# A change to a kernel

A Trainium2 kernel in Tile. Each change is traced through the code before it is run; then its result is given, and at the end why.

## The inputs

From the reference program:

~~~python
D_MODEL = 2048
BATCH = 1
SEQ = 256
DEPTH = 2
SGU_CHUNK = 128
SGU_GROUPS = 8
SGU_HEAD = 128
SGU_WIDTH = SGU_GROUPS * SGU_HEAD
MLA_HEADS = 8
MLA_Q_RANK = 512
MLA_KV_RANK = 512
MLA_NOPE = 128
MLA_ROPE = 64
MLA_V = 128
ROPE_THETA = 10000.0
ATTN_BLOCK = 128
HYB_IN = 2 * SGU_WIDTH + MLA_Q_RANK + MLA_KV_RANK + MLA_ROPE
HYB_MIX = SGU_WIDTH + MLA_HEADS * MLA_V
SSM_INNER = 2 * D_MODEL
SSM_HEAD_DIM = 64
SSM_HEADS = SSM_INNER // SSM_HEAD_DIM
SSM_GROUPS = 8
SSM_STATE = 128
SSM_CONV = 5
SSM_CHUNK = 256
SSM_CONV_CH = SSM_INNER + 2 * SSM_GROUPS * SSM_STATE
SSM_IN = SSM_INNER + SSM_CONV_CH + 2 * SSM_HEADS
FFN_HIDDEN = 4 * D_MODEL
N_EVEN = (DEPTH + 1) // 2
N_ODD = DEPTH // 2
EPS = 1e-6
kernel_name = 'hybrid_gmlp_mla_mamba2_adaln_encoder'
_first_inputs = setup_inputs
~~~

The reference program's inputs, by name, type and shape:

~~~text
x: float32 [1, 256, 2048]
c: float32 [1, 2048]
positions: int32 [1, 256]
ada_w: float32 [2, 2048, 12288]
ada_b: float32 [2, 12288]
norm_mix_g: float32 [2, 2048]
norm_ffn_g: float32 [2, 2048]
ffn_w1: float32 [2, 2048, 8192]
ffn_w2: float32 [2, 8192, 2048]
hyb_w_in: float32 [1, 2048, 3136]
sgu_norm_g: float32 [1, 1024]
sgu_w: float32 [1, 8, 128, 128]
sgu_b: float32 [1, 8, 128]
mla_q_norm_g: float32 [1, 512]
mla_kv_norm_g: float32 [1, 512]
mla_w_uq: float32 [1, 512, 1536]
mla_w_ukv: float32 [1, 512, 2048]
hyb_w_out: float32 [1, 2048, 2048]
ssm_w_in: float32 [1, 2048, 10368]
ssm_conv_w: float32 [1, 5, 6144]
ssm_conv_b: float32 [1, 6144]
ssm_dt_bias: float32 [1, 2, 64]
ssm_a_log: float32 [1, 2, 64]
ssm_d: float32 [1, 64]
ssm_norm_g: float32 [1, 4096]
ssm_w_out: float32 [1, 4096, 2048]
final_norm_g: float32 [2048]
~~~

## The kernel

This version passes the check below. Parts that the changes do not touch are left out, as marked.

~~~python
import math
from contextlib import ExitStack
import concourse.bass as bass
import concourse.tile as tile
from concourse import mybir
from concourse._compat import with_exitstack
F32 = mybir.dt.float32
F32R = mybir.dt.float32r
I32 = mybir.dt.int32
AF = mybir.ActivationFunctionType
ALU = mybir.AluOpType
AX = mybir.AxisListType
P = 128
S = 256
D = 2048
HALF = D // 2
KT = D // P
EPS = 1e-6
HEADS = 8
SCALE = (128 + 64) ** -0.5
GELU_C = math.sqrt(2.0 / math.pi)
PC = {}
# ... lines 23 to 30 left out
NPRM = _o
CC = {"ident": (0, 128), "rot": (128, 256), "invf": (256, 257), "tf": (257, 769), "tb": (769, 1281)}
NCST = 1281
SH1, SC1, G1, SH2, SC2, G2 = range(6)
ON_PE = (0, G1)
BY_TILE = ((0, SC1), (0, SH1), *((l, j) for l in range(2) for j in (SC2, SH2, G2)))
# ... lines 37 to 56 left out
):
    nc = tc.nc
    keep = ctx.enter_context(tc.tile_pool(name="keep", bufs=1))
    acts = {"A": ctx.enter_context(tc.tile_pool(name="actA", bufs=16))}
    wp = ctx.enter_context(tc.tile_pool(name="wp", bufs=3))
    ev = ctx.enter_context(tc.tile_pool(name="ev", bufs=9))
    pso = ctx.enter_context(tc.tile_pool(name="pso", bufs=4, space=bass.MemoryType.PSUM))
    ps1 = ctx.enter_context(tc.tile_pool(name="ps1", bufs=1, space=bass.MemoryType.PSUM))
    psm = ctx.enter_context(tc.tile_pool(name="psm", bufs=3, space=bass.MemoryType.PSUM))
    dram = ctx.enter_context(tc.tile_pool(name="dram", bufs=1, space=bass.MemoryType.DRAM))
    def sc(dt=F32):
        return ev.tile([P, S], dt, name="s")
    def bank():
        return psm.tile([P, 2 * S], F32, name="m")
    def pair():
        return acts["B"].tile([P, 2, S], F32, name="B")
    def flat(a):
        return a.rearrange("p a t -> p (a t)")
    cT = keep.tile([P, KT], F32, name="cT")
    nc.sync.dma_start(cT, cT_d)
    cst = keep.tile([P, 257], F32, name="cst")
# ... lines 78 to 81 left out
    x = keep.tile([P, KT, S], F32, name="x")
    for i in range(4):
        nc.sync.dma_start(x[:, 4 * i:4 * i + 4, :], xT[:, 4 * i:4 * i + 4, :])
    prm = keep.tile([P, NPRM], F32, name="prm")
# ... lines 86 to 90 left out
    def pr(name, i=None, n=1):
        a, b = PC[name]
        return prm[:, a:b] if i is None else prm[:, a + i:a + i + n]
    avg = {}
    for n in (D, 512):
        avg[n] = keep.tile([P, P], F32, name=f"avg{n}")
        nc.vector.memset(avg[n], 1.0 / n)
    epsc = keep.tile([P, 2], F32, name="epsc")
# ... lines 99 to 101 left out
    nc.scalar.activation(condT := keep.tile([P, KT], F32, name="condT"), cT, AF.Tanh, scale=0.5)
    nc.vector.scalar_tensor_tensor(condT, condT, 1.0, cT, op0=ALU.add, op1=ALU.mult)
    nc.vector.tensor_scalar(condT, condT, 0.5, None, op0=ALU.mult)
    def spread_cond(pool):
        cond = pool.tile([P, D], F32, name="cond")
        nc.gpsimd.dma_start(cond, cr_d[0].partition_broadcast(P))
        for i in range(4):
            v = cond[:, i * 512:(i + 1) * 512]
            pc = bank()
            nc.scalar.activation(pc, v, AF.Tanh, scale=0.5)
            nc.vector.scalar_tensor_tensor(v, pc, 1.0, v, op0=ALU.add, op1=ALU.mult)
        return cond
# ... lines 114 to 118 left out
    def more(*pools):
        for name, r in rings.items():
            r[1:] = [(wp, 3)] + [(pool, n[name]) for pool, n in pools if n.get(name)]
        stream["look"] = sum(n for _, n in rings["whi"][1:]) - 1
    def slot(name, width, dt=F32):
        i, pools = rings[name][0], rings[name][1:]
        rings[name][0] += 1
        i %= sum(n for _, n in pools)
        for pool, n in pools:
            if i < n:
                return pool.tile([P, width], dt, name=name, bufs=n)
            i -= n
    more()
    def load(src):
        raw = slot("raw", D)
        nc.sync.dma_start(raw, src)
        return raw
# ... lines 136 to 149 left out
    def chunk():
        stream["used"] += 1
        return 2 * stream["used"] - 2
    def cut(w, a, n):
        st = stream
        i = w + a // HALF
        while len(st["halves"]) <= i + st["look"] and (st["cur"] or st["next"] < len(st["src"])):
            next_half()
        hi, lo = st["halves"][i]
        a %= HALF
        return hi[:, a:a + n], lo[:, a:a + n]
    def mm(o, w, s, act, first, last, clear=True):
        hi, lo = cut(w, s * P, P)
        if o.shape[-1] == S:
            for n, (a, b) in enumerate(((hi, 0), (hi, 1), (lo, 0))):
                nc.tensor.matmul(
                    o, a, act[:, b, :], start=clear and first and n == 0, stop=last and n == 2,
                    skip_group_check=True,
                )
            return
        nc.tensor.matmul(o, hi, flat(act), start=first, stop=False, skip_group_check=True)
        nc.tensor.matmul(o[:, :S], lo, act[:, 0, :], start=False, stop=last, skip_group_check=True)
    def acc_tile():
        return pso.tile([P, 2 * S], F32, name="o")
    def spare_bank():
        return ps1.tile([P, 2 * S], F32, name="p1")
    def gemm(hl, single=False):
        o = acc_tile()
        if single:
            o = o[:, :S]
        n = len(hl)
        for k in range(n):
            if k % KT == 0:
                w = chunk()
            mm(o, w, k % KT, hl[k], k == 0, k == n - 1)
        return o
    def gemm4(hl, n=None, spare=True, feed=None, hook=None, single=False):
        os = [spare_bank() if spare and m == 0 else acc_tile() for m in range(4)]
        if single:
            os = [o[:, :S] for o in os]
        n = n or len(hl)
        for k in range(n):
            if feed is not None:
                feed(k)
            if k % 4 == 0:
                w = chunk()
            for m in range(4):
                mm(os[m], w, (k % 4) * 4 + m, hl[k], k == 0, k == n - 1)
            if hook is not None:
                hook(k)
        return os
    def gemm16(hl, feed):
        banks = [spare_bank()] + [acc_tile() for _ in range(4)] + [bank() for _ in range(3)]
        os = [b[:, i * S:(i + 1) * S] for b in banks for i in range(2)]
        for k in range(KT):
            feed(k)
            w = chunk()
            for m in range(16):
                mm(os[m], w, m, hl[k], k == 0, k == KT - 1, m % 2 == 0)
        return os
    def total(o, bias=None, scale=None, out=None):
        if o.shape[-1] == S:
            r = sc() if out is None else out
            if bias is not None:
                nc.scalar.activation(r, o, AF.Identity, bias=bias)
            elif scale is not None:
                nc.scalar.activation(r, o, AF.Copy, scale=scale)
            else:
                nc.scalar.copy(r, o)
            return r
        b = sc()
        if bias is not None:
            nc.scalar.activation(b, o[:, S:], AF.Identity, bias=bias)
        elif scale is not None:
            nc.scalar.activation(b, o[:, S:], AF.Copy, scale=scale)
        else:
            nc.scalar.copy(b, o[:, S:])
        r = sc() if out is None else out
        if scale is not None:
            nc.vector.scalar_tensor_tensor(r, o[:, :S], scale, b, op0=ALU.mult, op1=ALU.add)
        else:
            nc.vector.tensor_tensor(r, o[:, :S], b, op=ALU.add)
        return r
    def split_into(hl, a):
        nc.scalar.copy(hl[:, 0, :], a)
        nc.vector.tensor_tensor(hl[:, 1, :], a, hl[:, 0, :].bitcast(F32), op=ALU.subtract)
        return hl
    def split(a, tag, pool=None):
        return split_into((pool or acts[tag]).tile([P, 2, S], F32R, name=tag), a)
    mod = {(l, j): keep.tile([P, KT], F32, name=f"mod{l}{j}") for l in range(2) for j in range(6)}
# ... lines 240 to 268 left out
    def ada_sum(l, j, t, raw):
        m = mod[l, j]
        ins = nc.vector.scalar_tensor_tensor(
            raw, raw, 0.5, state["cond"], op0=ALU.mult, op1=ALU.mult, accum_out=m[:, t:t + 1]
        )
        if state["pin"]:
            state["pin"] -= 1
            tc.keep_in_program_order(ins)
        if t == KT - 1 and (l, j) not in BY_TILE:
            t0 = KT // 2 if (l, j) == ON_PE else 0
            nc.vector.tensor_tensor(m[:, t0:], m[:, t0:], pr("adab", (l * 6 + j) * KT + t0, KT - t0), op=ALU.add)
    def ada_queue(js, over, skip=0):
        state["todo"] += js
        state["rate"] = len(state["todo"]) / over
        state["due"] = -skip * state["rate"]
    def ada_units():
        state["due"] += state["rate"]
        while state["due"] >= 1.0 and state["todo"]:
            state["due"] -= 1.0
            ada_unit(*state["todo"].pop(0))
    def ada_held():
        held, state["hold"] = state["hold"] or [], None
        for u in held:
            ada_sum(*u)
    def ada_flush():
        while state["todo"]:
            ada_unit(*state["todo"].pop(0))
    def units(*js):
        return [(l, j, t) for l, j in js for t in range(KT)]
    def gains(l, name, j):
        g = keep.tile([P, KT], F32, name=f"gs{l}{name}")
        nc.vector.scalar_tensor_tensor(g, mod[l, j], 1.0, pr(name), op0=ALU.add, op1=ALU.mult)
        return g
    def sumsq(a, acc, first):
        if first:
            nc.scalar.activation(acc, a, AF.Square)
            return
        sq = sc()
        nc.scalar.activation(sq, a, AF.Square)
        nc.vector.tensor_tensor(acc, acc, sq, op=ALU.add)
    def tables():
        tc.keep_in_program_order(nc.scalar.preload_act_table_set("natural_log_exp_and_others"))
    def rsqrts(rs, vs, eps):
        for r, v in zip(rs, vs):
            nc.scalar.activation(r, v, AF.Ln, bias=eps)
        for r in rs:
            nc.scalar.activation(r, r, AF.Exp, scale=-0.5)
        for r, v in zip(rs, vs):
            t = sc()[:, :r.shape[-1]]
            nc.vector.scalar_tensor_tensor(t, v, eps, r, op0=ALU.add, op1=ALU.mult)
            nc.vector.scalar_tensor_tensor(t, t, -0.5, r, op0=ALU.mult, op1=ALU.mult)
            nc.vector.scalar_tensor_tensor(r, t, 1.5, r, op0=ALU.add, op1=ALU.mult)
    def colmean(parts, n):
        ms = bank()[:, :S]
        for i, a in enumerate(parts):
            nc.tensor.matmul(ms, avg[n], a, start=i == 0, stop=i == len(parts) - 1, skip_group_check=True)
        return ms
    def rms(parts, n):
        r = ev.tile([P, S], F32, name="rstd", bufs=1)
        rsqrts([r], [colmean(parts, n)], eps1)
        return r
    def xstats():
        return keep.tile([P, 2, S], F32, name="xacc", tag="xacc", bufs=1)
    def xstat(acc, t):
        if t == KT - 1:
            tc.keep_in_program_order(nc.vector.tensor_tensor(acc[:, 1, :], x[:, t, :], x[:, t, :], op=ALU.mult))
        else:
            sumsq(x[:, t, :], acc[:, 0, :], t == 0)
    def h_tile(t, r, gs, sh, fast=False):
        n = sc()
        nc.vector.tensor_tensor(n, x[:, t, :], r, op=ALU.mult)
        h = acts["A"].tile([P, 2, S], F32R, name="A")
        if fast:
            nc.scalar.activation(h[:, 0, :], n, AF.Identity, bias=sh, scale=gs)
            nc.vector.tensor_scalar(n, n, gs, sh, op0=ALU.mult, op1=ALU.add)
            nc.vector.tensor_tensor(h[:, 1, :], n, h[:, 0, :].bitcast(F32), op=ALU.subtract)
            return h
        nc.scalar.activation(n, n, AF.Identity, bias=sh, scale=gs)
        return split_into(h, n)
    def feeder(acc, cols):
        r = rms([acc[:, 0, :], acc[:, 1, :]], D)
        state["pin"] = 3
        hl = []
        def feed(k):
            if k == 1:
                ada_held()
            while len(hl) < min(k + 4, KT):
                t = len(hl)
                hl.append(h_tile(t, r, *cols(t), t < 2))
        return hl, feed
    def need(l, j, t):
        if (l, j, t) in state["todo"]:
            state["todo"].remove((l, j, t))
            ada_unit(l, j, t)
    def bias(l, j, t):
        i = (l * 6 + j) * KT + t
        return pr("adab")[:, i:i + 1]
    def by_tile(l, name, jc, jh, t):
        need(l, jc, t)
        need(l, jh, t)
        gs, sh = mod[l, jc][:, t:t + 1], mod[l, jh][:, t:t + 1]
        nc.vector.scalar_tensor_tensor(gs, gs, bias(l, jc, t), pr(name, t), op0=ALU.add, op1=ALU.mult)
        nc.vector.tensor_tensor(sh, sh, bias(l, jh, t), op=ALU.add)
        return gs, sh
    def columns(gs, sh):
        return lambda t: (gs[:, t:t + 1], sh[:, t:t + 1])
    def add_x(t, o, g):
        for i in range(o.shape[-1] // S):
            nc.vector.scalar_tensor_tensor(
                x[:, t, :], o[:, i * S:(i + 1) * S], g[:, t:t + 1], x[:, t, :], op0=ALU.mult, op1=ALU.add
            )
    def ffn(l, hl, feed, acc, rest, over, then=None, extra=(), done=lambda: None):
        g2 = mod[l, G2]
        with ExitStack() as es:
            fp = es.enter_context(tc.tile_pool(name="fp", bufs=1))
            b2 = None
            more(*extra, (fp, dict(raw=1, whi=1, wlo=1)))
            for half in range(2):
                hid = []
                def f1(o):
                    t = total(o)
                    nc.vector.scalar_tensor_tensor(t, t, 0.0, t, op0=ALU.max, op1=ALU.mult)
                    hid.append(split(t, "B") if len(hid) < 16 else split(t, "B2", b2))
                os = []
                if half == 0:
                    os = gemm16(hl, feed)
                    done()
                    more((fp, dict(raw=1, whi=1, wlo=1)))
                    b2 = es.enter_context(tc.tile_pool(name="b2", reuse_waits="tile", bufs=16))
                    ada_queue(units((l, G2)) + rest, over)
                for o in os:
                    f1(o)
                for m in range(len(os), 32):
                    f1(gemm(hl))
                for m in range(KT):
                    if half == 0:
                        need(l, G2, m)
                        nc.vector.tensor_tensor(g2[:, m:m + 1], g2[:, m:m + 1], bias(l, G2, m), op=ALU.add)
                    if half == 1 and m == KT - 1:
                        tables()
                        more()
                    add_x(m, gemm(hid, half == 1 and m == KT - 1), g2)
                    if half == 1:
                        xstat(acc, m)
                        if then is not None:
                            then(m)
    def rotary(cos, sin, pi_):
        ang = sc()
        k = sc()
        nc.vector.tensor_copy(ang, pi_)
        nc.vector.tensor_scalar(ang, ang, invf, None, op0=ALU.mult)
        magic = 1.5 * 2.0 ** 23
        nc.vector.tensor_scalar(k, ang, 1.0 / (2.0 * math.pi), magic, op0=ALU.mult, op1=ALU.add)
        nc.vector.tensor_scalar(k, k, magic, None, op0=ALU.subtract)
        rest, e = 2.0 * math.pi, 5
        for i in range(4):
            part = math.floor(rest * 2.0 ** e) / 2.0 ** e if i < 3 else rest
            nc.vector.scalar_tensor_tensor(ang, k, -part, ang, op0=ALU.mult, op1=ALU.add)
            rest -= part
            e += 8
        lim = 3.1415925
        nc.vector.tensor_scalar(k, ang, lim, -lim, op0=ALU.min, op1=ALU.max)
        nc.scalar.activation(sin, k, AF.Sin)
        nc.vector.tensor_scalar(ang, ang, math.pi / 2, None, op0=ALU.add)
        nc.vector.tensor_scalar(k, ang, math.pi, None, op0=ALU.is_gt)
        nc.vector.scalar_tensor_tensor(ang, k, -2.0 * math.pi, ang, op0=ALU.mult, op1=ALU.add)
        nc.vector.tensor_scalar(k, ang, lim, -lim, op0=ALU.min, op1=ALU.max)
        nc.scalar.activation(cos, k, AF.Sin)
    def start(cos, sin, first, pool):
        with tc.tile_pool(name="sp", reuse_waits="tile", bufs=1) as sp:
            more((pool, dict(raw=3)), (sp, dict(raw=4)))
            pairs = []
            for i in range(8):
                sq = sp.tile([P, 2, S], F32, name="sq", bufs=3) if i else sp.tile([P, 2, S], F32, name="sq0")
# ... lines 443 to 448 left out
            def feed(k):
                while len(hl) < min(k + 2, KT):
                    t = len(hl)
                    gs, sh = by_tile(0, "mix0", SC1, SH1, t)
                    n = sp.tile([P, S], F32, name="h32", bufs=4)
                    nc.vector.tensor_tensor(n, x[:, t, :], r, op=ALU.mult)
                    nc.scalar.activation(n, n, AF.Identity, bias=sh, scale=gs)
                    h32.append(n)
                    hl.append(split(n, "A"))
            pi_ = sp.tile([P, S], I32, name="pi", bufs=1)
# ... lines 459 to 461 left out
            for kt in range(KT):
                feed(kt)
                if kt == 4:
                    rotary(cos, sin, pi_)
# ... lines 466 to 470 left out
                for ch in range(2):
                    for tt in range(2):
                        nc.tensor.matmul(
                            ov[tt][ch], h32[kt][:, tt * P:(tt + 1) * P], w[:, ch * 512:(ch + 1) * 512],
                            start=kt == 0, stop=kt == KT - 1, skip_group_check=True,
                        )
                if kt == KT - 1:
# ... lines 478 to 480 left out
                for m in range(8):
                    nc.tensor.matmul(
                        oq[m], w[:, (8 + m) * P:(9 + m) * P], h32[kt],
                        start=kt == 0 and m % 2 == 0, stop=kt == KT - 1, skip_group_check=True,
                    )
        return hl, ov, oq
    def hybrid(acc, pool):
        cos = pool.tile([P, S], F32, name="cos")
        sin = pool.tile([P, S], F32, name="sin")
# ... lines 490 to 498 left out
        hl, ov, oq = start(cos, sin, first, pool)
        acts["B"] = ctx.enter_context(tc.tile_pool(name="actB", reuse_waits="tile", bufs=16))
        state["rate"] = 1.0
        with ExitStack() as es:
            hp = es.enter_context(tc.tile_pool(name="hp", reuse_waits="tile", bufs=1))
            ht = es.enter_context(tc.tile_pool(name="ht", reuse_waits="tile", bufs=2))
            g1 = mod[0, G1]
            def t512():
                return ht.tile([P, 2, S], F32, name="t512", bufs=3)
            state["rows"] = t512
            accq = hp.tile([P, S], F32, name="accq")
            acck = hp.tile([P, S], F32, name="acck")
            def latent(o, t, a, name):
                r = o
                sumsq(r, a, t == 0)
                hlt = acts["B"].tile([P, 2, S], F32R, name="B")
                g = pr(name, t)
                nc.scalar.activation(hlt[:, 0, :], r, AF.Copy, scale=g)
                nc.vector.scalar_tensor_tensor(
                    hlt[:, 1, :], r, g, hlt[:, 0, :].bitcast(F32), op0=ALU.mult, op1=ALU.subtract
                )
                return hlt
            qlat = [latent(oq[t], t, accq, "qn") for t in range(4)]
            klat = [latent(oq[4 + t], t, acck, "kvn") for t in range(4)]
            wst = [flat(pair()) for _ in range(2)]
            bst = [flat(pair()) for _ in range(2)]
            for i in range(2):
                nc.gpsimd.dma_start(wst[i], wsT[:, i * 512:(i + 1) * 512])
                nc.gpsimd.dma_start(bst[i], bs[i * 512:(i + 1) * 512].partition_broadcast(P))
            vg = [[flat(pair()) for _ in range(2)] for _ in range(2)]
            for tt in range(2):
                for ch in range(2):
                    nc.scalar.copy(vg[tt][ch], ov[tt][ch])
            def rope(dst, q):
                rq = bank()[:, :S]
                nc.tensor.matmul(rq, rot, q, start=True, stop=True)
                t = sc()
                nc.vector.tensor_tensor(t, rq, sin, op=ALU.mult)
                nc.vector.tensor_tensor(dst, q, cos, op=ALU.mult)
                nc.vector.tensor_tensor(dst, dst, t, op=ALU.add)
            def gelu2(dst, src, n):
                a = sc() if n == S else flat(t512())
                nc.scalar.activation(a, src, AF.Square, scale=math.sqrt(0.044715))
                nc.vector.scalar_tensor_tensor(a, a, 1.0, src, op0=ALU.add, op1=ALU.mult)
                nc.scalar.activation(a, a, AF.Tanh, scale=GELU_C)
                nc.vector.scalar_tensor_tensor(dst, a, 1.0, src, op0=ALU.add, op1=ALU.mult)
            mv = hp.tile([P, 2, 2], F32, name="mv")
            rv = hp.tile([P, 2], F32, name="rv")
            sts = [hp.tile([P, 2, 6], F32, name=f"st{tt}") for tt in range(2)]
            def v_gelu(tt, ch):
                gelu2(vg[tt][ch], vg[tt][ch], 512)
                nc.vector.bn_stats(sts[tt][:, ch, :], vg[tt][ch])
                if ch == 1:
                    nc.vector.bn_aggr(mv[:, tt, :], sts[tt])
            rq, rk = accq, acck
            rkc = hp.tile([P, 2], F32, name="rkc")
            def norms():
                pm = bank()
                nc.tensor.matmul(pm[:, 0:S], avg[512], accq, start=True, stop=True)
                nc.tensor.matmul(pm[:, S:], avg[512], acck, start=True, stop=True)
                pk = bank()
                for tt in range(2):
                    nc.tensor.matmul(
                        pk[:, tt:tt + 1], acck[:, tt * P:(tt + 1) * P], avg[512][:, 0:1], start=True, stop=True
                    )
                rsqrts([rq, rk, rkc], [pm[:, 0:S], pm[:, S:], pk[:, 0:2]], eps1)
                rsqrts([rv], [mv[:, :, 1]], epsc[:, 1:2])
            def v_norm(tt, ch):
                nc.vector.tensor_scalar(
                    vg[tt][ch], vg[tt][ch], mv[:, tt, 0:1], rv[:, tt:tt + 1], op0=ALU.subtract, op1=ALU.mult
                )
            ug = []
            for g in range(8):
                if g < 4:
                    v_gelu(g // 2, g % 2)
                elif g == 6:
                    norms()
                u = total(gemm(hl, True))
                t = hp.tile([P, S], F32, name=f"u{g}")
                gelu2(t, u, S)
                ug.append(t)
            for i in range(4):
                v_norm(i // 2, i % 2)
            kpe = total(gemm(hl, True))
            kr = sc()
            rope(kr, kpe)
            kAB = hp.tile([P, 2, S], F32, name="kAB")
            nc.gpsimd.memset(kAB, 0.0)
            nc.scalar.copy(kAB[0:64, 0, :], kr[0:64])
            nc.scalar.copy(kAB[64:128, 1, :], kr[64:128])
            qn, qr, kn = [], [], []
            slots = []
            def half_a():
                if not slots:
                    t = acts["A"].tile([P, 2, S], F32, name="A")
                    slots.extend([t[:, 0, :], t[:, 1, :]])
                return slots.pop(0)
            def low_rank(lat):
                w = chunk()
                for i in range(4):
                    o = acc_tile()
                    o = o[:, :S]
                    for kt in range(4):
                        hi, lo = cut(w, (i * 4 + kt) * P, P)
                        for n, (a, b) in enumerate(((hi, 0), (hi, 1), (lo, 0))):
                            nc.tensor.matmul(
                                o, a, lat[kt][:, b, :], start=kt == 0 and n == 0, stop=kt == 3 and n == 2,
                                skip_group_check=True,
                            )
                    yield o
            mixed = []
            def gate_tile(g):
                pm = bank()[:, :S]
                s = slice((g % 4) * P, (g % 4 + 1) * P)
                for tt in range(2):
                    nc.tensor.matmul(
                        pm[:, tt * P:(tt + 1) * P], vg[tt][g // 4][:, s], wst[g // 4][:, s], start=True, stop=True
                    )
                t = sc()
                nc.vector.scalar_tensor_tensor(
                    t.rearrange("p (a i) -> p a i", a=2), pm.rearrange("p (a i) -> p a i", a=2), pr("sgu", g),
                    bst[g // 4][:, s][:, None, :].to_broadcast([P, 2, P]), op0=ALU.mult, op1=ALU.add,
                )
                nc.vector.scalar_tensor_tensor(ug[g], t, 0.5, ug[g], op0=ALU.mult, op1=ALU.mult)
            state["rate"] = 0.4
            for j in range(3):
                for i, o in enumerate(low_rank(qlat)):
                    m = 4 * j + i
                    q = half_a()
                    if m < 8:
                        nc.vector.tensor_tensor(q, o, rq, op=ALU.mult)
                        qn.append(q)
                    else:
                        r = sc()
                        nc.vector.tensor_tensor(r, o, rq, op=ALU.mult)
                        rope(q, r)
                        qr.append(q)
            for j in range(2):
                for i, o in enumerate(low_rank(klat)):
                    q = half_a()
                    nc.vector.tensor_tensor(q, o, rk, op=ALU.mult)
# ... lines 640 to 642 left out
            for ch in range(2):
                w = chunk()
                ov = [acc_tile(), acc_tile()]
                for kt in range(4):
                    hi, lo = cut(w, kt * 512, 512)
                    for tt in range(2):
                        s = slice(tt * P, (tt + 1) * P)
                        for n, (a, b) in enumerate(((0, hi), (0, lo), (1, hi))):
                            nc.tensor.matmul(
                                ov[tt], klat[kt][:, a, s], b,
                                start=kt == 0 and n == 0, stop=kt == 3 and n == 2, skip_group_check=True,
                            )
                for tt in range(2):
                    va[tt, ch] = flat(acts["A"].tile([P, 2, S], F32, name="A"))
                    nc.scalar.activation(va[tt, ch], ov[tt], AF.Copy, scale=rkc[:, tt:tt + 1])
            mixed += [split(t, "B") for t in ug]
            def head_scores(h):
                s = bank()
                sv = s.rearrange("p (a t) -> p a t", a=2)
                for qt in range(2):
                    c = slice(qt * P, (qt + 1) * P)
                    nc.tensor.matmul(sv[:, qt, :], qn[h][:, c], kn[h], start=True, stop=False, skip_group_check=True)
                    nc.tensor.matmul(
                        sv[:, qt, :], qr[h // 2][:, c], kAB[:, h % 2, :], start=False, stop=True, skip_group_check=True
                    )
                mx = ht.tile([P, 2], F32, name="mx")
                nc.vector.tensor_reduce(mx, sv, axis=AX.X, op=ALU.max)
                nc.vector.tensor_scalar(mx, mx, -SCALE, None, op0=ALU.mult)
                p = t512()
                sm = ht.tile([P, 2], F32, name="sm")
                for qt in range(2):
                    nc.scalar.activation(
                        p[:, qt, :], sv[:, qt, :], AF.Exp, bias=mx[:, qt:qt + 1], scale=SCALE, accum_out=sm[:, qt:qt + 1]
                    )
                nc.vector.reciprocal(sm, sm)
                for qt in range(2):
                    nc.scalar.activation(p[:, qt, :], p[:, qt, :], AF.Copy, scale=sm[:, qt:qt + 1])
                return p
            def head_out(h, p):
                pt = bank().rearrange("p (a t) -> p a t", a=2)
                for qt in range(2):
                    for kt in range(2):
                        nc.tensor.transpose(pt[:, kt, qt * P:(qt + 1) * P], p[:, qt, kt * P:(kt + 1) * P], ident)
                ps = t512()
                nc.scalar.copy(ps, pt)
                o = bank()[:, :S]
                for kt in range(2):
# ... lines 690 to 701 left out
            state["rate"] = 0.75
            os = gemm4(mixed, spare=False, single=True)
            for m in range(KT):
                if m == KT - 1:
                    tables()
                if m == 13:
                    state["hold"] = []
                add_x(m, os[m] if m < 4 else gemm(mixed, True), g1)
                xstat(acc, m)
    def mamba(hl, feed):
        y2 = [None] * 32
        with ExitStack() as es:
            mp = es.enter_context(tc.tile_pool(name="mp", reuse_waits="tile", bufs=1))
            mt = es.enter_context(tc.tile_pool(name="mt", reuse_waits="tile", bufs=2))
            more((mp, dict(whi=1, wlo=1)))
            tri = [pair() for _ in range(2)]
            for d in range(2):
                nc.gpsimd.dma_start(flat(tri[d]), cst_d[:, 257 + d * 512:769 + d * 512])
            hcw = mp.tile([P, 240], F32, name="hcw")
            nc.scalar.mul(hcw, pr("cw"), 0.5)
            hcb = mp.tile([P, 48], F32, name="hcb")
            nc.scalar.mul(hcb, pr("cb"), 0.5)
            xps = [mp.tile([P, S + 4], F32, name=f"xp{i}") for i in range(3)]
            for xp in xps:
                nc.gpsimd.memset(xp, 0.0)
            cnt = [0]
            def conv_silu(o, ch, dst):
                xp = xps[cnt[0] % 3]
                cnt[0] += 1
                total(o, out=xp[:, 2:2 + S])
                v = sc()
                nc.scalar.activation(
                    v, xp[:, 0:S], AF.Identity, bias=hcb[:, ch:ch + 1], scale=hcw[:, ch * 5:ch * 5 + 1]
                )
                for i in range(1, 5):
                    nc.vector.scalar_tensor_tensor(
                        v, xp[:, i:i + S], hcw[:, ch * 5 + i:ch * 5 + i + 1], v, op0=ALU.mult, op1=ALU.add
                    )
                th = sc()
                nc.scalar.activation(th, v, AF.Tanh)
                nc.vector.scalar_tensor_tensor(dst, th, 1.0, v, op0=ALU.add, op1=ALU.mult)
            cumD = dram.tile([P, S], F32, name="cumD")
            dtT = mp.tile([P, 2, P], F32, name="dtT")
            cumT = mp.tile([P, 2, P], F32, name="cumT")
            def decay(o):
                dx = total(o, bias=pr("dtb"))
                e, s, s2, q = sc(), sc(), sc(), sc()
                both = pair()
                dt, dA = both[:, 0, :], both[:, 1, :]
                nc.vector.scalar_tensor_tensor(e, dx, -1.0, dx, op0=ALU.mult, op1=ALU.max)
                nc.scalar.activation(e, e, AF.Exp, scale=-1.0)
                nc.vector.tensor_scalar(s, e, 2.0, None, op0=ALU.add)
                nc.vector.reciprocal(s, s)
                nc.vector.tensor_tensor(s, s, e, op=ALU.mult)
                nc.vector.tensor_tensor(s2, s, s, op=ALU.mult)
                nc.vector.tensor_scalar(q, s2, 2.0 / 17, None, op0=ALU.mult)
                for n in (15, 13, 11, 9, 7, 5, 3):
                    nc.vector.scalar_tensor_tensor(q, q, 2.0 / n, s2, op0=ALU.add, op1=ALU.mult)
                nc.vector.scalar_tensor_tensor(q, q, 2.0, s, op0=ALU.add, op1=ALU.mult)
                nc.vector.scalar_tensor_tensor(dt, dx, 0.0, q, op0=ALU.max, op1=ALU.add)
                ea = mt.tile([P, 1], F32, name="ea", bufs=1)
                nc.scalar.activation(ea, pr("alog"), AF.Exp)
                nc.vector.tensor_scalar(dA, dt, ea, -1.0, op0=ALU.mult, op1=ALU.mult)
                return dt, dA
            def sums(dt, dA):
                pt = bank()
                for i, src in enumerate((dt, dA)):
                    for tt in range(2):
                        nc.tensor.transpose(
                            pt[:, (i * 2 + tt) * P:(i * 2 + tt + 1) * P], src[:, tt * P:(tt + 1) * P], ident
                        )
                dAT = sc().rearrange("p (a t) -> p a t", a=2)
                nc.scalar.copy(flat(dtT), pt[:, :S])
                nc.scalar.copy(flat(dAT), pt[:, S:])
                pc = bank()
                for d in range(2):
                    for tt in range(2):
                        nc.tensor.matmul(
                            pc[:, d * S:(d + 1) * S], dAT[:, tt, :], tri[d][:, tt, :],
                            start=tt == 0, stop=tt == 1, skip_group_check=True,
                        )
                cum = pair()[:, 0, :]
                nc.scalar.copy(cum[0:64], pc[0:64, 0:S])
                nc.scalar.copy(cum[64:128], pc[64:128, S:])
                nc.gpsimd.dma_start(cumD, cum)
                return cum
            def turn(cum):
                pn = bank()
                for tt in range(2):
                    nc.tensor.transpose(pn[:, tt * P:(tt + 1) * P], cum[:, tt * P:(tt + 1) * P], ident)
                nc.scalar.copy(flat(cumT), pn[:, :S])
            later = []
            step = [0]
            def after(n, fn, *a):
                later.append((step[0] + n, fn, a))
            def tick(n):
                step[0] = n
                due = [t for t in later if t[0] <= n]
                later[:] = [t for t in later if t[0] > n]
                for _, fn, a in due:
                    fn(*a)
            ysqs = []
            class Group:
                def __init__(self, g):
                    self.g = g
                    self.xs = [None] * 4
                    self.zt = [None] * 4
                    self.ws = {}
                    self.cu = [None] * 4
                    n = 10 * g
                    plan = [(3, self.products)] + [(5 + t, self.x_tokens, t) for t in range(4)]
                    plan += [(9 + t, self.y_tile, t) for t in range(4)]
                    plan += [(i if g else max(i, 5), self.weights, k // 2, k % 2) for k, i in enumerate((5, 6, 7, 8, 9, 10, 10, 11))]
                    plan += [(i, self.load_cu, t) for t, i in enumerate((3, 4, 7, 9))]
                    later.extend((n + i, fn, a) for i, fn, *a in plan)
                def load_cu(self, t):
                    h0 = self.g * 8 + t * 2
                    self.cu[t] = mt.tile([P, 2, 2, S], F32, name="cu", bufs=2)
                    nc.gpsimd.dma_start(
                        self.cu[t], cumD.rearrange("(d h) t -> d h t", d=2)[:, h0:h0 + 2, :].partition_broadcast(P)
                    )
                def b_tile(self, o):
                    self.bT = mt.tile([P, S], F32, name="bT", bufs=1)
                    conv_silu(o, 32 + self.g, self.bT)
                def c_tile(self, o):
                    self.cT = mt.tile([P, S], F32, name="cT", bufs=1)
                    conv_silu(o, 40 + self.g, self.cT)
                def products(self):
                    pc = bank()
                    for tt in range(2):
                        nc.tensor.matmul(
                            pc[:, tt * S:(tt + 1) * S], self.bT[:, tt * P:(tt + 1) * P], self.cT, start=True, stop=True
                        )
                    cb = self.cb = mt.tile([P, 2, 384], F32, name="cb", bufs=1)
                    nc.scalar.copy(cb[:, 0, 0:256], pc[:, 0:256])
                    nc.scalar.copy(cb[:, 1, 128:384], pc[:, 256:512])
                    def side(dst, src, sign):
                        nc.gpsimd.affine_select(
                            dst, src, pattern=[[sign, P]], compare_op=ALU.is_ge, fill=0.0, base=0,
                            channel_multiplier=-sign,
                        )
                    side(cb[:, 0, 256:384], cb[:, 0, 0:128], -1)
                    side(cb[:, 0, 0:128], cb[:, 0, 0:128], 1)
                    side(cb[:, 1, 0:128], cb[:, 1, 256:384], 1)
                    side(cb[:, 1, 256:384], cb[:, 1, 256:384], -1)
                def x_tile(self, t, o):
                    xt = self.xs[t] = mt.tile([P, S], F32, name="xs", bufs=4)
                    conv_silu(o, self.g * 4 + t, xt)
                def x_tokens(self, t):
                    if t == 0:
                        self.xT = mt.tile([P, 2, 512], F32, name="xT", bufs=1)
                    px = bank()
                    for tt in range(2):
                        nc.tensor.transpose(px[:, tt * P:(tt + 1) * P], self.xs[t][:, tt * P:(tt + 1) * P], ident)
                    nc.scalar.copy(
                        self.xT[:, :, t * P:(t + 1) * P], px[:, :S].rearrange("p (a q) -> p a q", a=2)
                    )
                def weights(self, t, hh):
                    h = self.g * 8 + t * 2 + hh
                    w = self.ws[t, hh] = mt.tile([P, 2, 384], F32, name="ww", bufs=4)
                    for tt in range(2):
                        fi = slice(0, 256) if tt == 0 else slice(128, 256)
                        bi = slice(0, 128) if tt == 0 else slice(0, 256)
                        nf = fi.stop - fi.start
                        nc.scalar.activation(
                            w[:, tt, 0:nf], self.cu[t][:, 0, hh, fi], AF.Relu, bias=cumT[:, tt, h:h + 1], scale=-1.0
                        )
                        nc.scalar.activation(
                            w[:, tt, nf:384], self.cu[t][:, 1, hh, bi], AF.Relu,
                            bias=cumT[:, tt, 64 + h:65 + h], scale=-1.0,
                        )
                    nc.scalar.activation(w, w, AF.Exp, scale=-1.0)
                    for tt, cut_ in enumerate((256, 128)):
                        for d, (c0, c1) in enumerate(((0, cut_), (cut_, 384))):
                            nc.vector.scalar_tensor_tensor(
                                w[:, tt, c0:c1], w[:, tt, c0:c1], dtT[:, tt, d * 64 + h:d * 64 + h + 1],
                                self.cb[:, tt, c0:c1], op0=ALU.mult, op1=ALU.mult,
                            )
                    nc.vector.tensor_tensor(w[:, :, 0:P], w[:, :, 0:P], w[:, :, 256:384], op=ALU.add)
                def z_tile(self, t, o):
                    z = total(o, scale=0.5)
                    zt = self.zt[t] = mt.tile([P, S], F32, name="zt", bufs=3)
                    nc.scalar.activation(zt, z, AF.Tanh)
                    nc.vector.scalar_tensor_tensor(zt, zt, 1.0, z, op0=ALU.add, op1=ALU.mult)
                def y_tile(self, t):
                    j = self.g * 4 + t
                    py = spare_bank()
                    for n, (tt, i0, i1, w0) in enumerate(((0, 0, 256, 0), (1, 128, 256, 0), (1, 0, 128, 128))):
                        for hh in range(2):
                            c0 = t * P + hh * 64
                            nc.tensor.matmul(
                                py[hh * 64:(hh + 1) * 64, i0:i1], self.xT[:, tt, c0:c0 + 64],
                                self.ws[t, hh][:, tt, w0:w0 + i1 - i0], start=n == 0, stop=n == 2, skip_group_check=True,
                            )
                    if j % 2 == 0:
                        Group.ybuf = pair()
                    y = y2[j] = Group.ybuf[:, j % 2, :]
                    nc.vector.scalar_tensor_tensor(
                        y, self.xs[t], pr("d", j), py[:, :S], op0=ALU.mult, op1=ALU.add
                    )
                    nc.vector.tensor_tensor(y, y, self.zt[t], op=ALU.mult)
                    if t == 0:
                        ysqs.append(mt.tile([P, S], F32, name="ysq", bufs=4))
                    sumsq(y, ysqs[-1], t == 0)
                    if j in (7, 15, 23):
                        after(2, self.norms, j // 4 - 1)
                        for i in range(8):
                            after(3 + i, self.scale_y, j - 7 + i)
                @staticmethod
                def norms(g0):
                    m = bank()
                    ms = [m[:, n * S:(n + 1) * S] for n in range(2)]
                    for n in range(2):
                        nc.tensor.matmul(ms[n], avg[512], ysqs[g0 + n], start=True, stop=True)
                    rsqrts(ysqs[g0:g0 + 2], ms, eps1)
                @staticmethod
                def scale_y(j):
                    nc.vector.scalar_tensor_tensor(
                        y2[j], y2[j], pr("sn", j), ysqs[j // 4], op0=ALU.mult, op1=ALU.mult
                    )
            os = gemm4(hl, KT, feed=feed, single=True)
            dt, dA = decay(os[0])
            for g in range(8):
                gr = Group(g)
                tiles_ = [gr.b_tile, gr.c_tile] + [lambda o, t=t: gr.x_tile(t, o) for t in range(4)]
                tiles_ += [lambda o, t=t: gr.z_tile(t, o) for t in range(4)]
                for i, fn in enumerate(tiles_):
                    if g == 7 and i == 8:
                        more()
                    o = os[1 + i] if g == 0 and i < 3 else gemm(hl, True)
                    if g == 0 and i == 2:
                        cum = sums(dt, dA)
                    if g == 0 and i == 5:
                        turn(cum)
                    if g > 0 or i >= 4:
                        tick(10 * g + i)
                    fn(o)
            ya = [split(y2[j], "A") for j in range(16)]
            tables()
            while later:
                tick(step[0] + 1)
            Group.norms(6)
        def rest(k):
            j = 16 + k
            if j < 32:
                if j >= 24:
                    Group.scale_y(j)
                ya.append(split(y2[j], "B") if j < 31 else split_into(last, y2[j]))
        return ya, rest
    def mamba_out(ya, rest, acc, pool):
        with tc.tile_pool(name="op", reuse_waits="tile", bufs=1) as op:
            def hook(k):
                rest(k)
                if k == 6:
                    more((op, dict(raw=2)))
            os = gemm4(ya, 32, hook=hook)
            for m in range(KT):
                if m == 4:
                    state["cond"] = spread_cond(pool)
                    ada_queue(units((1, SH2)), 20)
                if m == KT - 1:
                    tables()
                    more()
                add_x(m, os[m] if m < 4 else gemm(ya, m == KT - 1), mod[1, G1])
                xstat(acc, m)
            ada_flush()
    acc = xstats()
    last = keep.tile([P, 2, S], F32R, name="last")
    with tc.tile_pool(name="c1", bufs=1, side="right") as c1:
        state["cond"] = spread_cond(c1)
        cx_stack = ExitStack()
        cx = cx_stack.enter_context(tc.tile_pool(name="cx", bufs=1, reuse_waits="tile", side="right"))
        hybrid(acc, cx)
        ada_queue([], 16)
        hl, feed = feeder(acc, lambda t: by_tile(0, "ffn0", SC2, SH2, t))
        acc = xstats()
        ffn(0, hl, feed, acc, units((1, SC1), (1, SH1), (1, G1), (1, SC2)), 108, extra=((cx, dict(raw=3)),), done=cx_stack.close)
        ada_flush()
    hl, feed = feeder(acc, columns(gains(1, "mix1", SC1), mod[1, SH1]))
    acc = xstats()
    ya, rest = mamba(hl, feed)
    c2 = ctx.enter_context(tc.tile_pool(name="c2", reuse_waits="tile", bufs=1))
    mamba_out(ya, rest, acc, c2)
    hl, feed = feeder(acc, lambda t: by_tile(1, "ffn1", SC2, SH2, t))
    acc = xstats()
    ffn(1, hl, feed, acc, [], 30, lambda m: nc.scalar.activation(x[:, m, :], x[:, m, :], AF.Copy, scale=pr("fin", m)))
    r = rms([acc[:, 0, :], acc[:, 1, :]], D)
    for i, j in ((0, 1), (1, 4), (4, 8), (8, 12), (12, 16)):
        v = x[:, i:j, :]
        nc.vector.tensor_tensor(v, v, r[:, None, :].to_broadcast([P, j - i, S]), op=ALU.mult)
        nc.sync.dma_start(out[:, i:j, :], v)
_ORDER = ["xT", "cT", "cr", "pos", "prm", "cst", "wsT", "bs", "ada", "w_st", "w_hyb", "w_f1", "w_f2", "w_ssm", "w_so"]
def _layout(inp):
# ... lines 995 to 997 left out
    def cols(v):
        return np.asarray(v).reshape(-1, P).T
    def tiles(w):
        k, n = w.shape
        return w.reshape(k // P, P, n // P, P).transpose(2, 1, 0, 3)
    def first4(w):
        t = tiles(w[:, :512])
        t = t.reshape(4, P, -1, 4, P)
        return t.transpose(2, 1, 3, 0, 4).reshape(-1, P, KT * P)
    def first16(w):
        return w[:, :D].reshape(-1, P, D)
    def wide(w):
        k = w.shape[0]
        return w.reshape(k // 512, 4, P, 512).transpose(0, 2, 1, 3).reshape(k // 512, P, D)
    def deep(w):
        t = tiles(w)
        n = t.shape[0]
        return t.reshape(n, P, 2, KT * P).transpose(0, 2, 1, 3).reshape(2 * n, P, KT * P)
    flat = lambda t: t.reshape(t.shape[0], P, -1)
    a = {}
    a["xT"] = inp["x"][0].T.reshape(KT, P, S).transpose(1, 0, 2)
# ... lines 1019 to 1031 left out
    for m in range(P):
        if m % 64 < 32:
            rot[m + 32, m] = -1.0
        else:
            rot[m - 32, m] = 1.0
    half = 32
# ... lines 1038 to 1041 left out
    a["cst"] = np.concatenate([np.eye(P, dtype=f32), rot, np.tile(invf, 4)[:, None], tf, tb], axis=1)
    a["wsT"] = inp["sgu_w"][0].transpose(2, 0, 1).reshape(P, 8 * P)
    a["bs"] = inp["sgu_b"][0].reshape(-1)
    ada = inp["ada_w"].transpose(0, 2, 1).reshape(192, P, D).copy()
    l, j = ON_PE
    ada[(l * 6 + j) * KT:(l * 6 + j) * KT + KT // 2] = (
# ... lines 1048 to 1055 left out
    def small(wm):
        t = tiles(wm)
        return t.reshape(t.shape[0] // 4, 4, P, 4, P).transpose(0, 2, 1, 3, 4).reshape(-1, P, D)
# ... lines 1059 to 1061 left out
    a["w_hyb"] = np.concatenate([
        flat(tiles(u)), flat(tiles(np.concatenate([kp, kp], axis=1))),
        small(uq), small(ukv[:, :, :128].reshape(512, 1024)), wide(uv[:, :512]), wide(uv[:, 512:]),
        first4(wo), flat(tiles(wo[:, 512:])),
    ])
    a["w_f1"] = np.stack([
        np.concatenate([first16(w1), flat(tiles(w1[:, D:]))]) for w1 in inp["ffn_w1"]
    ])
    a["w_f2"] = np.stack([
# ... lines 1071 to 1077 left out
    w = np.concatenate([dt] + order, axis=1)
    a["w_ssm"] = np.concatenate([first4(w), flat(tiles(w[:, 512:]))])
    wo = inp["ssm_w_out"][0]
    a["w_so"] = np.concatenate([first4(wo), deep(wo[:, 512:])])
    return a
def kernel(**inputs):
# ... lines 1084 to 1089 left out
    for name in _ORDER:
        a = _np.ascontiguousarray(laid[name])
        arrays[f"in_{name}_dram"] = a
        args.append(nc.dram_tensor(f"in_{name}_dram", a.shape, mybir.dt.from_np(a.dtype), kind="ExternalInput").ap())
    args.append(nc.dram_tensor("out_0_dram", (P, KT, S), F32, kind="ExternalOutput").ap())
# ... lines 1095 to 1100 left out
~~~

## The check

Each version is built for the chip and then run in the instruction-level simulator with its race detector on. The run must end, and the outputs must be finite and agree with the reference within bounds. A version can fail by a data race, a semaphore race, a deadlock, NaN or inf, wrong values, a read of memory that it has not written, or a refusal by the build. The simulator fills memory that was never written with NaN and refuses most reads of bytes that still belong to an earlier tile. Tile gives a tile its slot at its first write; tiles of one tag take their slots in the order in which the code first writes them, while other ready work may be reordered; a deadlock over slots is found when the kernel is built.

## Change 1, to the kernel above

~~~diff
--- before.py
+++ after.py
@@ -742,7 +742,8 @@
                 nc.vector.scalar_tensor_tensor(dst, th, 1.0, v, op0=ALU.add, op1=ALU.mult)
             cumD = dram.tile([P, S], F32, name="cumD")
             dtT = mp.tile([P, 2, P], F32, name="dtT")
-            cumT = mp.tile([P, 2, P], F32, name="cumT")
+            lnT = mp.tile([P, 2, P], F32, name="lnT")
+            lnM = mp.tile([P, 64], F32, name="lnM")
             def decay(o):
                 dx = total(o, bias=pr("dtb"))
                 e, s, s2, q = sc(), sc(), sc(), sc()
@@ -771,8 +772,19 @@
                             pt[:, (i * 2 + tt) * P:(i * 2 + tt + 1) * P], src[:, tt * P:(tt + 1) * P], ident
                         )
                 dAT = sc().rearrange("p (a t) -> p a t", a=2)
-                nc.scalar.copy(flat(dtT), pt[:, :S])
+                nc.vector.tensor_scalar(flat(dtT), pt[:, :S], 1e-37, None, op0=ALU.max)
                 nc.scalar.copy(flat(dAT), pt[:, S:])
+                e = sc()
+                nc.scalar.activation(flat(lnT), flat(dtT), AF.Ln)
+                nc.scalar.activation(e, flat(lnT), AF.Exp, scale=-1.0)
+                nc.vector.tensor_tensor(e, e, flat(dtT), op=ALU.mult)
+                nc.vector.scalar_tensor_tensor(flat(lnT), e, -1.0, flat(lnT), op0=ALU.add, op1=ALU.add)
+                m2 = sc()[:, :64]
+                nc.vector.tensor_tensor(lnM, lnT[:, 0, :64], lnT[:, 0, 64:], op=ALU.max)
+                nc.vector.tensor_tensor(m2, lnT[:, 1, :64], lnT[:, 1, 64:], op=ALU.max)
+                nc.vector.tensor_tensor(lnM, lnM, m2, op=ALU.max)
+                v = lnT.rearrange("p a (d h) -> p a d h", d=2)
+                nc.vector.tensor_tensor(v, lnM[:, None, None, :].to_broadcast([P, 2, 2, 64]), v, op=ALU.subtract)
                 pc = bank()
                 for d in range(2):
                     for tt in range(2):
@@ -789,7 +801,7 @@
                 pn = bank()
                 for tt in range(2):
                     nc.tensor.transpose(pn[:, tt * P:(tt + 1) * P], cum[:, tt * P:(tt + 1) * P], ident)
-                nc.scalar.copy(flat(cumT), pn[:, :S])
+                nc.vector.tensor_tensor(flat(lnT), flat(lnT), pn[:, :S], op=ALU.add)
             later = []
             step = [0]
             def after(n, fn, *a):
@@ -864,19 +876,14 @@
                         bi = slice(0, 128) if tt == 0 else slice(0, 256)
                         nf = fi.stop - fi.start
                         nc.scalar.activation(
-                            w[:, tt, 0:nf], self.cu[t][:, 0, hh, fi], AF.Relu, bias=cumT[:, tt, h:h + 1], scale=-1.0
+                            w[:, tt, 0:nf], self.cu[t][:, 0, hh, fi], AF.Relu, bias=lnT[:, tt, h:h + 1], scale=-1.0
                         )
                         nc.scalar.activation(
                             w[:, tt, nf:384], self.cu[t][:, 1, hh, bi], AF.Relu,
-                            bias=cumT[:, tt, 64 + h:65 + h], scale=-1.0,
+                            bias=lnT[:, tt, 64 + h:65 + h], scale=-1.0,
                         )
-                    nc.scalar.activation(w, w, AF.Exp, scale=-1.0)
-                    for tt, cut_ in enumerate((256, 128)):
-                        for d, (c0, c1) in enumerate(((0, cut_), (cut_, 384))):
-                            nc.vector.scalar_tensor_tensor(
-                                w[:, tt, c0:c1], w[:, tt, c0:c1], dtT[:, tt, d * 64 + h:d * 64 + h + 1],
-                                self.cb[:, tt, c0:c1], op0=ALU.mult, op1=ALU.mult,
-                            )
+                    nc.scalar.activation(w, w, AF.Exp, bias=lnM[:, h:h + 1], scale=-1.0)
+                    nc.vector.tensor_tensor(w, w, self.cb, op=ALU.mult)
                     nc.vector.tensor_tensor(w[:, :, 0:P], w[:, :, 0:P], w[:, :, 256:384], op=ALU.add)
                 def z_tile(self, t, o):
                     z = total(o, scale=0.5)
@@ -919,7 +926,7 @@
                     nc.vector.scalar_tensor_tensor(
                         y2[j], y2[j], pr("sn", j), ysqs[j // 4], op0=ALU.mult, op1=ALU.mult
                     )
-            os = gemm4(hl, KT, feed=feed, single=True)
+            os = gemm4(hl, KT, feed=feed)
             dt, dA = decay(os[0])
             for g in range(8):
                 gr = Group(g)
@@ -928,7 +935,7 @@
                 for i, fn in enumerate(tiles_):
                     if g == 7 and i == 8:
                         more()
-                    o = os[1 + i] if g == 0 and i < 3 else gemm(hl, True)
+                    o = os[1 + i] if g == 0 and i < 3 else gemm(hl)
                     if g == 0 and i == 2:
                         cum = sums(dt, dA)
                     if g == 0 and i == 5:
~~~

### Trace

1. The diff, in order.
 - `cumT` [P,2,128] is removed. `lnT` of the same shape and `lnM` [P,64] enter `mp`.
 - `sums`: `dtT` is evacuated by VectorE with `max 1e-37`. New Ln and Exp activations, a correction, maxima over four slices, then `lnM - lnT` in place. Two more `sc()` tiles, `e` and `m2`, tag "s".
 - `turn`: adds the PSUM transpose `pn` to `lnT`.
 - `weights`: biases come from `lnT`, Exp gets bias `lnM[:, h:h+1]`, and one multiply by `self.cb` replaces four operations with `dtT`.
 - `gemm4` and `gemm` in mamba lose `single=True`.

2. Names and bytes. `cumT` was read in `turn` and `weights` only, both rewritten. `lnT` takes its 1024 bytes per partition, so growth is 256 bytes for `lnM`. The pool total cannot be formed from the printed lines, and this growth is small.

3. Does the `dtT` evacuation keep its layout? `pt` columns are (i*2+tt)*128. With i=0, columns 0:256 are dt for tt=0 and tt=1, which is `pt[:, :S]`. VectorE reads PSUM and writes SBUF as fp32, with one tensor input, so the operand is legal. 1e-37 is a normal fp32 number. dt is a softplus built from `max(dx,0)+q`, so the clamp acts only where dt is practically zero.

4. Can the logarithm produce inf or NaN? The smallest input is 1e-37, whose log is about -85.2. `exp(85.2)` is about 1e37, below 3.4e38. The product with dt is about 1. The correction `(e - 1) + lnT` is one Newton step y + (dt·exp(-y) - 1), with the right sign. The Trainium skill's ScalarE page measures exp within 165 ULP on [1,2) and computes 187 ULP from the tables over [-10,10]; for the usual dt that leaves an error of order 1e-5 in the log. Ln and Exp both sit in `natural_log_exp_and_others`, and the build places loads before activations that need them. Nothing non-finite arises.

5. The maxima. `lnM = max(lnT[:,0,:64], lnT[:,0,64:])`, `m2` the same for tt=1, then the max of both. For partition p and head h this covers two token tiles and two directions. The later view `p a (d h)` with d=2 puts head h of direction d at column d*64+h. For h=63, d=1 that is column 127, inside the row. The broadcast `lnM[:, None, None, :]` to [P,2,2,64] has steps 0,0,1, three free dims, matching `v`. Output equals in1 element by element, so a streaming in-place subtract reads each element before it is replaced. Both inputs start at partition 0. After it `lnT = lnM - ln dt`, nonnegative everywhere.

6. Is `lnT` complete before `weights`? For g=0, `sums` runs at i=2 and `turn` at i=5, before `tick(5)`. First weights for group 0 sit at `max(i,5)` = 5. So the traced order is sums, turn, tick(5), weights(0,0). The add in `turn` takes SBUF `lnT` and PSUM `pn`, one PSUM operand. The RAW and WAR edges on `lnT` and `lnM` come from tile tracking. For g=7 nothing writes them again. `cu[0]` is loaded at tick(4), since step 3 is due there, before its reader. `products` is also due at tick(4), so `cb` is written before weights.

7. Is the algebra the same in the unmasked area? Before: `exp(-relu(cumT_j - cu_i)) * dt_j * cb`. Now the Relu argument is `cumT_j + lnM - ln dt_j - cu_i`. Where the mask keeps values, `cumT_j - cu_i` is at least 0 up to rounding, because dA is negative and cum accumulates it; the added offset is nonnegative, so Relu does not cut. Exp then gives `exp(lnM - lnM + ln dt_j - (cumT_j - cu_i))` = dt_j·exp(cu_i - cumT_j). That matches.

8. What about the masked area? Relu may clamp to 0 there, giving `exp(lnM)`, at most the largest dt; unclamped values are smaller. Finite, and `cb` is 0 there by `affine_select`. No inf times 0. An offset without the shift by `lnM` would have let Relu clip dt above 1; the max over all four slices closes exactly that.

9. Column layout of `w`. tt=0: 0:256 forward, 256:384 backward. tt=1: nf=128, 0:128 forward, 128:384 backward. dt sources per segment were `dtT[:, tt, d*64+h]`, with cuts 256 and 128; the biases now use h and 64+h over the same ranges. All 384 columns are written. `cb` is [P,2,384]: row 0 has 0:256 copied and 256:384 selected; row 1 has 128:384 copied and 0:128 selected. Every byte read by the single multiply is written. The last head, h=63, reads `lnM[:, 63:64]` and `lnT[:, tt, 127:128]`, in bounds.

10. Rounding: adding the offset to cum rounds at half an ulp of |cum|. For |cum| near 1000 that is about 3e-5 relative in the weight. This is small, though the bounds themselves are not printed.

11. Wide gemm. `mm` with width 512 issues hi against `flat(act)`, [P,512] in one 2 KiB bank, start at k=0, then lo against `act[:,0,:]` into columns 0:256 with start False. Columns 0:256 hold hi·hi + lo·hi and 256:512 hold hi·lo. Would the clearing spoil anything? The PSUM page says `first_mm` clears the whole bank's bits; each accumulator owns its bank, and the four `gemm4` outputs are one `p1` and three `o` tiles. No group shares a bank, so the sums survive.

12. Consumers of the wide result. `decay`: `total` puts the bias on the upper half only, then adds the lower, so bias enters once. `z_tile`: scale 0.5 on both halves. `conv_silu`: `out=xp[:,2:258]` is written by VectorE after ScalarE writes `b`; zero borders stay. ACT and DVE reading the same bank are ordered through `b`. No consumer still takes raw `o`.

13. Slots of tag "s", 9 of them. `decay` holds dx, e, s, s2, q, with `b` short: six at most. `sums` holds dAT, e, m2; none waits on a later tile of the tag. `conv_silu` adds one `b`. A cycle would need ten simultaneous lives, far from this. For "o", os[1..3] plus one gemm output make four, as bufs=4; os[1] is consumed by `b_tile` before the i=3 gemm. `next_half` is partly left out, but the chunks and cut calls are unchanged in count and order.

14. Weighing. The riskiest new access is the read of `lnT` and `lnM` as biases in `weights`; `turn(cum)` standing before `tick(5)` closes it, and the max over all four slices keeps Relu harmless. Residual doubt lies in the extra rounding and the two-None broadcast view. The forecast is a pass.

Verdict before the run: it passes the check (chance of passing: 88 in 100).

### Result

The version passed the check. It also gave the right result on a Trainium2 chip.

## Why change 1 passed

A near version produced NaN or inf:

~~~text
NonfiniteError: dt.float32@cu_10595_set+512:[[1024, 128], [1, 128]]_acted has 6585 nonfinite elements, 40.191650390625%
~~~

From that version to this one:

~~~diff
--- before.py
+++ after.py
@@ -744,4 +744,5 @@
             dtT = mp.tile([P, 2, P], F32, name="dtT")
             lnT = mp.tile([P, 2, P], F32, name="lnT")
+            lnM = mp.tile([P, 64], F32, name="lnM")
             def decay(o):
                 dx = total(o, bias=pr("dtb"))
@@ -779,4 +780,10 @@
                 nc.vector.tensor_tensor(e, e, flat(dtT), op=ALU.mult)
                 nc.vector.scalar_tensor_tensor(flat(lnT), e, -1.0, flat(lnT), op0=ALU.add, op1=ALU.add)
+                m2 = sc()[:, :64]
+                nc.vector.tensor_tensor(lnM, lnT[:, 0, :64], lnT[:, 0, 64:], op=ALU.max)
+                nc.vector.tensor_tensor(m2, lnT[:, 1, :64], lnT[:, 1, 64:], op=ALU.max)
+                nc.vector.tensor_tensor(lnM, lnM, m2, op=ALU.max)
+                v = lnT.rearrange("p a (d h) -> p a d h", d=2)
+                nc.vector.tensor_tensor(v, lnM[:, None, None, :].to_broadcast([P, 2, 2, 64]), v, op=ALU.subtract)
                 pc = bank()
                 for d in range(2):
@@ -795,5 +802,5 @@
                 for tt in range(2):
                     nc.tensor.transpose(pn[:, tt * P:(tt + 1) * P], cum[:, tt * P:(tt + 1) * P], ident)
-                nc.vector.tensor_tensor(flat(lnT), flat(lnT), pn[:, :S], op=ALU.subtract)
+                nc.vector.tensor_tensor(flat(lnT), flat(lnT), pn[:, :S], op=ALU.add)
             later = []
             step = [0]
@@ -870,10 +877,12 @@
                         nf = fi.stop - fi.start
                         nc.scalar.activation(
-                            w[:, tt, 0:nf], self.cu[t][:, 0, hh, fi], AF.Exp, bias=lnT[:, tt, h:h + 1]
+                            w[:, tt, 0:nf], self.cu[t][:, 0, hh, fi], AF.Relu, bias=lnT[:, tt, h:h + 1], scale=-1.0
                         )
                         nc.scalar.activation(
-                            w[:, tt, nf:384], self.cu[t][:, 1, hh, bi], AF.Exp, bias=lnT[:, tt, 64 + h:65 + h]
+                            w[:, tt, nf:384], self.cu[t][:, 1, hh, bi], AF.Relu,
+                            bias=lnT[:, tt, 64 + h:65 + h], scale=-1.0,
                         )
-                    nc.vector.scalar_tensor_tensor(w, w, 3e38, self.cb, op0=ALU.min, op1=ALU.mult)
+                    nc.scalar.activation(w, w, AF.Exp, bias=lnM[:, h:h + 1], scale=-1.0)
+                    nc.vector.tensor_tensor(w, w, self.cb, op=ALU.mult)
                     nc.vector.tensor_tensor(w[:, :, 0:P], w[:, :, 0:P], w[:, :, 256:384], op=ALU.add)
                 def z_tile(self, t, o):
~~~

The easiest place to break is the masked half of `w`. There `cu_i - cumT_j` is positive and grows with the decay, and `self.cb` supplies its zero only after the exponential. The near version fed that difference straight into `AF.Exp` with `lnT` as bias.

Its message fits. `cu` has rows of 1024, so offset 512 with 128 columns is direction 1, `hh` 0, `bi = slice(0, 128)`, the backward call for `tt` 0. 6585 of 128·128 = 16384 results were non-finite, 40.19 percent, which fits the masked triangle of one square. The overflow stands in the activation's own output, so the `3e38` clamp in the following VectorE line came too late.

This version applies `AF.Relu` to `cumT_j + lnM - ln dt_j - cu_i` first. The second activation then computes `exp(lnM - relu)`, which cannot exceed `exp(lnM)`, the largest dt of that partition and head over two token tiles and two directions. Finite times the zero in `cb` is zero.

`lnM` also keeps the kept half intact up to rounding: `lnM - ln dt_j` is never negative, so Relu does not cut a dt above 1. The deciding rule, that no activation result may be non-finite even where a mask follows, comes from the message; the bound comes from the code.

The trace in hindsight. The forecast was right. Step 8 decided it: Relu bounds the masked area by `exp(lnM)` before `cb` multiplies, exactly what the near version lacked. Steps 5 and 7 support it with the maximum over four slices and the algebra. No step that carries the verdict is false, but two details are. Step 2 says that `cumT` was read in `turn`; `turn` wrote it, and only `weights` read it. Step 13 calls `next_half` partly left out, but no line of its body is printed. Recounted: 256 bytes for `lnM`, column 127 for h=63, half an ulp of about 3e-5 near 1000, and four "o" tiles in use. Step 13 leaned on that unprinted `next_half`, and step 10 on unprinted bounds. The pass settles the doubts about rounding and about the `lnM[:, None, None, :]` view, in the simulator and on the chip. No chip run of the near version is shown.

To carry over. When a factor is folded into the bias of an exponential that is masked afterwards, check that the exponent is bounded in the masked region before the exponential. Check also that the offset stays nonnegative, so the clamp cuts nothing in the kept region.
